# A change to a kernel

A Trainium2 kernel in Tile. Each change is traced through the code before it is run; then its result is given, and at the end why.

## The inputs

From the reference program:

~~~python
D_MODEL = 1024
BATCH = 1
SEQ = 512
DEPTH = 2
MIX_WIDTH = D_MODEL
S5_WIDTH = MIX_WIDTH // 2
S5_GROUP_DIM = 16
S5_GROUPS = S5_WIDTH // S5_GROUP_DIM
S5_STATE = 64
S5_DT_MIN = 1e-3
S5_DT_MAX = 1e-1
HG_WIDTH = MIX_WIDTH - S5_WIDTH
HG_HEADS = 4
HG_HEAD_DIM = HG_WIDTH // HG_HEADS
GLA_HEADS = 4
GLA_KEY_WIDTH = D_MODEL // 2
GLA_VALUE_WIDTH = D_MODEL
GLA_DK = GLA_KEY_WIDTH // GLA_HEADS
GLA_DV = GLA_VALUE_WIDTH // GLA_HEADS
GLA_GATE_RANK = 16
GLA_GATE_NORM = 16.0
CHUNK = 64
FFN_HIDDEN = -(-8 * D_MODEL // (3 * 256)) * 256
N_EVEN = (DEPTH + 1) // 2
N_ODD = DEPTH // 2
EVEN_IN = S5_WIDTH + 4 * HG_WIDTH
ODD_IN = 2 * GLA_KEY_WIDTH + 2 * GLA_VALUE_WIDTH
N_MOD = 6
EPS = 1e-6
kernel_name = "hybrid_s5_hgrn2_gla_adaln_block"
~~~

The reference program's inputs, by name, type and shape:

~~~text
x: float32 [1, 512, 1024]
c: float32 [1, 1024]
ada_w: float32 [2, 1024, 6144]
ada_b: float32 [2, 6144]
norm_mix_g: float32 [2, 1024]
norm_ffn_g: float32 [2, 1024]
ev_w_in: float32 [1, 1024, 2560]
ev_w_out: float32 [1, 1024, 1024]
s5_lam_re: float32 [1, 32, 64]
s5_lam_im: float32 [1, 32, 64]
s5_b_re: float32 [1, 32, 64, 16]
s5_b_im: float32 [1, 32, 64, 16]
s5_c_re: float32 [1, 32, 16, 64]
s5_c_im: float32 [1, 32, 16, 64]
s5_d: float32 [1, 512]
s5_log_step: float32 [1, 32]
s5_w_glu: float32 [1, 512, 512]
s5_b_glu: float32 [1, 512]
hg_lb_logits: float32 [3, 512]
hg_norm_g: float32 [1, 128]
od_w_in: float32 [1, 1024, 3072]
od_w_a1: float32 [1, 1024, 16]
od_w_a2: float32 [1, 16, 512]
od_b_a: float32 [1, 512]
gla_norm_g: float32 [1, 256]
od_w_out: float32 [1, 1024, 1024]
ffn_w1: float32 [2, 1024, 2816]
ffn_w3: float32 [2, 1024, 2816]
ffn_w2: float32 [2, 2816, 1024]
final_norm_g: float32 [1024]
~~~

## The kernel

This version passes the check below. Parts that the changes do not touch are left out, as marked.

~~~python
import math
from contextlib import ExitStack, nullcontext
import concourse.bass as bass
import concourse.tile as tile
from concourse import mybir
from concourse._compat import with_exitstack
F32 = mybir.dt.float32
F32R = mybir.dt.float32r
U32 = mybir.dt.uint32
U8 = mybir.dt.uint8
I32 = mybir.dt.int32
AF = mybir.ActivationFunctionType
ALU = mybir.AluOpType
AX = mybir.AxisListType
P = 128
D = 1024
T = 512
KT = D // P
NB = T // P
HID = 2816
S5W = 512
EPS = 1e-6
SLOTS = {"n": 4, "X": 4, "sc": 2, "r": 8, "s": 16, "t": 13}
TABLES = {
    AF.Silu: "silu_and_others", AF.Sin: "silu_and_others", AF.Sigmoid: "sigmoid_and_others",
    AF.Exp: "natural_log_exp_and_others", AF.Ln: "natural_log_exp_and_others",
    AF.Gelu_apprx_tanh: "gelu_apprx_tanh_and_others", AF.Sqrt: "sqrt_and_others",
}
TH = (slice(0, T // 2), slice(T // 2, T))
LEVELS = (1, 2, 4, 8, 16, 32, 64)
MAGIC = 12582912.0
TWO_PI = 6.2831850051879883
PI2_A = 6.28125
PI2_B = 0.0019350051879882812
PI2_C = 3.0199e-07
@with_exitstack
def trunk(
    ctx: ExitStack,
    tc: tile.TileContext,
    x, c, ada_w, ada_b, norm_mix_g, norm_ffn_g, ev_w_in, ev_w_out,
    s5_lam_re, s5_lam_im, s5_b_re, s5_b_im, s5_c_re, s5_c_im, s5_d, s5_log_step,
    s5_w_glu, s5_b_glu, hg_lb_logits, hg_norm_g, od_w_in, od_w_a1, od_w_a2, od_b_a,
    gla_norm_g, od_w_out, ffn_w1, ffn_w3, ffn_w2, final_norm_g,
    cst, lmask, out,
):
    nc = tc.nc
    x = x[0]
    out = out[0]
    cp = ctx.enter_context(tc.tile_pool(name="cp", bufs=1))
    wp = ctx.enter_context(tc.tile_pool(name="wp", bufs=3))
    xp = ctx.enter_context(tc.tile_pool(name="xp", bufs=1))
    hp = ctx.enter_context(tc.tile_pool(name="hp", bufs=2))
    tp = ctx.enter_context(tc.tile_pool(name="tp", bufs=1))
    ap = ctx.enter_context(tc.tile_pool(name="ap", bufs=2))
    sp = ctx.enter_context(tc.tile_pool(name="sp", bufs=4))
    pm = ctx.enter_context(tc.tile_pool(name="pm", bufs=4, space=bass.MemoryType.PSUM))
    pa = ctx.enter_context(tc.tile_pool(name="pa", bufs=2, space=bass.MemoryType.PSUM))
    def tt(name, tag, shape=(P, T), dtype=F32):
        return tp.tile(list(shape), dtype, tag=tag, name=name, bufs=SLOTS[tag])
    def sm(name, shape, dtype=F32, bufs=4):
        return sp.tile(list(shape), dtype, name=name, tag=name, bufs=bufs)
    def const(name, shape, dtype=F32):
        return cp.tile(list(shape), dtype, name=name, tag=name)
    def mm_ps(name, shape=(P, T)):
        return pm.tile(list(shape), F32, tag="mm", name=name)
    def ps_a(name, shape=(P, T)):
        return pa.tile(list(shape), F32, tag="a", name=name)
    def ps_b(name, shape=(P, T)):
        return pa.tile(list(shape), F32, tag="b", name=name)
    V, A, G, PE = nc.vector, nc.scalar, nc.gpsimd, nc.tensor
    def act(o, i, f, **kw):
        return A.activation(out=o, in_=i, func=f, **kw)
    table = {"set": None, "last": None}
    order = mybir.DependencyInfo(mybir.DependencyClass.NoSync, mybir.DependencyReason.DATA)
    def tact(o, i, f, **kw):
        def queue(new):
            if table["last"] is not None:
                tc.add_manual_dep(new.ins, table["last"].ins.name, order, reason="table sets in order")
            table["last"] = new
        if table["set"] != TABLES[f]:
            table["set"] = TABLES[f]
            queue(A.preload_act_table_set(TABLES[f]))
        ins = act(o, i, f, **kw)
        queue(ins)
        return ins
    def ttv(e, o, a, b, op):
        e.tensor_tensor(out=o, in0=a, in1=b, op=op)
    def tsv(e, o, a, s1, op0, s2=None, op1=None):
        if s2 is None:
            e.tensor_scalar(out=o, in0=a, scalar1=s1, scalar2=None, op0=op0)
        else:
            e.tensor_scalar(out=o, in0=a, scalar1=s1, scalar2=s2, op0=op0, op1=op1)
    def stt(o, a, s, b, op0, op1):
        V.scalar_tensor_tensor(out=o, in0=a, scalar=s, in1=b, op0=op0, op1=op1)
    cs = const("cs", [P, P + 2])
    nc.sync.dma_start(out=cs, in_=cst[:, 0 : P + 2])
    ident = cs[:, 0:P]
    gpar = cs[:, P : P + 2]
    rows2 = tt("rows2", "n", (32, P))
    nc.sync.dma_start(out=rows2[0:8, :], in_=c.rearrange("o (k p) -> (o k) p", p=P))
    xin = hp.tile([P, NB, D], F32, tag="h", name="xin", bufs=2)
    xtok = [xin[:, b, :] for b in range(NB)]
    for b in range(NB):
        nc.sync.dma_start(out=xtok[b], in_=x[b * P : (b + 1) * P, :])
    rows1 = tt("rows1", "n", (P, P))
    nc.sync.dma_start(out=rows1[0:96, :], in_=ada_b.rearrange("l (k p) -> (l k) p", p=P))
    nc.sync.dma_start(out=rows1[96:112, :], in_=norm_mix_g.rearrange("l (k p) -> (l k) p", p=P))
    nc.sync.dma_start(out=rows1[112:128, :], in_=norm_ffn_g.rearrange("l (k p) -> (l k) p", p=P))
    nc.scalar.dma_start(out=rows2[12:16, :], in_=s5_b_glu.rearrange("o (k p) -> (o k) p", p=P))
    nc.scalar.dma_start(out=rows2[16:28, :], in_=hg_lb_logits.rearrange("o (k p) -> (o k) p", p=P))
# ... lines 111 to 140 left out
    V.tensor_copy(out=cols2, in_=tps[:, 0:32])
    tact(cond, cols2[:, 0:8], AF.Silu)
    tps = ps_a("tps")
    PE.transpose(tps[:, 0:P], rows1, ident)
    V.tensor_copy(out=cols1, in_=tps[:, 0:P])
    def ada_loads():
        for l, pieces in later:
            n = 2 * len(pieces)
            r = P // n
            src = ada_w[l].rearrange("(k z r) n -> k r z n", z=2, r=r)
            for k in range(4 * n):
                wr = wp.tile([P, 2, T], F32, tag="ar", name=f"ar{l}{pieces[0]}{k}", bufs=2)
                for g in range(n):
                    c0 = pieces[g // 2] * D + g % 2 * T
                    nc.sync.dma_start(out=wr[g * r : g * r + r], in_=src[k, :, :, c0 : c0 + T])
                for j in range(2):
                    yield wr[:, j, :]
    def ada_run():
        loads = ada_loads()
        nxt = [next(loads) for _ in range(2)]
        for l, pieces in later:
            n = 2 * len(pieces)
            acc = ap.tile([P, T], F32, tag="acc", name=f"acc{l}{pieces[0]}", bufs=1)
            for k in range(8 * n):
                nxt.append(next(loads, None))
                w, c_ = nxt.pop(0), conds[n][:, k : k + 1]
                if k == 0:
                    ins = V.tensor_scalar(out=acc, in0=w, scalar1=c_, scalar2=None, op0=ALU.mult)
                else:
                    ins = V.scalar_tensor_tensor(out=acc, in0=w, scalar=c_, in1=acc, op0=ALU.mult, op1=ALU.add)
                tc.keep_in_program_order(ins)
                if k + 1 < 8 * n:
                    yield
            fp = ps_b(f"fold{l}{pieces[0]}")[:, 0 : 4 * n]
            for m in range(4):
                ins = PE.matmul(fp[:, m::4], lhsT=acc[:, m * P : (m + 1) * P], rhs=ind[n], start=True, stop=True)
                if m == 0:
                    tc.keep_in_program_order(ins)
            for j, i in enumerate(pieces):
                c0 = i * 8
                ttv(V, mod[:, l, c0 : c0 + 8], fp[:, j * 8 : j * 8 + 8], cols1[:, l * 48 + c0 : l * 48 + c0 + 8], ALU.add)
                if i in (1, 4):
                    g0 = 96 + (i // 4) * 16 + l * 8
                    stt(gsc[:, l * 2 + i // 4, :], mod[:, l, c0 : c0 + 8], 1.0, cols1[:, g0 : g0 + 8], ALU.add, ALU.mult)
                done.add((l, i))
            yield
    later = [(0, (2, 4)), (0, (3,)), (0, (5,)), (1, (1, 0)), (1, (2, 4)), (1, (3, 5))]
    done = {(0, 0), (0, 1)}
    ada = ada_run()
    def ada_steps():
        n, upto = pace
        for _ in range(n):
            if len(done) < 2 + upto:
                next(ada, None)
    def ada_need(*ps):
        while not done.issuperset(ps):
            next(ada)
    pace = [0, 0]
    xT = [xp.tile([P, T], F32, name=f"x{m}", tag=f"x{m}") for m in range(KT)]
    def wraw(src, nk, name, cols=P):
        raw = wp.tile([P, nk, cols], F32, tag="raw", name=f"raw_{name}", bufs=3)
        nc.sync.dma_start(out=raw, in_=src.rearrange("(k p) n -> p k n", p=P))
        return raw
    def wsplit(raw, nk, name, cols=P, e=nc.vector):
        hi = wp.tile([P, nk, cols], F32R, tag="whi", name=f"whi_{name}", bufs=3)
        act(hi, raw, AF.Copy)
        lo = wp.tile([P, nk, cols], F32R, tag="wlo", name=f"wlo_{name}", bufs=3)
        ttv(e, lo, raw, hi.bitcast(F32), ALU.subtract)
        return hi, lo
    def wload(src, nk, name, cols=P):
        w = wsplit(wraw(src, nk, name, cols), nk, name, cols)
        ada_steps()
        return w
    def split(e, src, name, th, tl):
        hi = tt(f"hi_{name}", th, dtype=F32R)
        lo = tt(f"lo_{name}", tl, dtype=F32R)
        act(hi, src, AF.Copy)
        ttv(e, lo, src, hi.bitcast(F32), ALU.subtract)
        return hi, lo
    def blocks(w, cols=slice(0, P)):
        return [tuple(z[:, k, cols] for z in w) for k in range(w[0].shape[1])]
    def proj(ps, ws, acts, ts=slice(0, T), ks=None):
        n = len(ws)
        for i, ((hi, lo), (ah, al)) in enumerate(zip(ws, acts, strict=True)):
            if ks and i not in ks:
                continue
            PE.matmul(ps, lhsT=hi, rhs=ah[:, ts], start=(i == 0), stop=False)
            PE.matmul(ps, lhsT=hi, rhs=al[:, ts], start=False, stop=False)
            ins = PE.matmul(ps, lhsT=lo, rhs=ah[:, ts], start=False, stop=(i == n - 1))
        return ins
    def proj_halves(todo, acts):
        for ts in TH:
            for ps, ws in todo:
                proj(ps[:, ts], ws, acts, ts)
    def proj_tok(src, acts, name):
        half = KT // 2
        ws = [wload(src[i * half * P : (i + 1) * half * P, :], half, f"{name}{i}", 2 * P) for i in range(2)]
        res = []
        for b0 in range(0, NB, 2):
            ps = mm_ps(f"{name}{b0}", (P, 2, 2 * P))
            for i in range(2):
                o = ps[:, i, :]
                s = slice((b0 + i) * P, (b0 + i + 1) * P)
                for k in range(KT):
                    ah, al = acts[k]
                    hi, lo = (z[:, k % half, :] for z in ws[k // half])
                    PE.matmul(o, lhsT=ah[:, s], rhs=hi, start=(k == 0), stop=False)
                    PE.matmul(o, lhsT=ah[:, s], rhs=lo, start=False, stop=False)
                    PE.matmul(o, lhsT=al[:, s], rhs=hi, start=False, stop=(k == KT - 1))
            res.append(ps)
        return res
    eps = const("eps", [P, 1])
    G.memset(eps, EPS)
    def inv_rms(name, ss, n, table=True):
        rs, t, v = (sm(f"{name}{i}", ss.shape) for i in ("rs", "nt", "nv"))
        if table:
            tact(rs, ss, AF.Sqrt, scale=1.0 / n, bias=eps)
        tsv(V, v, ss, 1.0 / n, ALU.mult, EPS, ALU.add)
        if table:
            V.reciprocal(out=rs, in_=rs)
        else:
            tsv(V, t.bitcast(I32), v.bitcast(I32), 1, ALU.logical_shift_right)
            tsv(V, rs.bitcast(I32), t.bitcast(I32), -1.0, ALU.mult, float(0x5F3759DF), ALU.add)
        for _ in range(1 if table else 3):
            ttv(V, t, rs, rs, ALU.mult)
            stt(t, t, -0.5, v, ALU.mult, ALU.mult)
            stt(rs, t, 1.5, rs, ALU.add, ALU.mult)
        return rs
    def norm_stats(name, z):
        ts, nb, pst, tag = TH[z], NB // 2, (ps_a, ps_b)[z], "nX"[z]
        sums = tt(f"na_{name}", tag, (P, 2, T // 2))
        for m in range(KT):
            sq = sums[:, m] if m < 2 else tt(f"nsq_{name}{m}", tag, (P, T // 2))
            act(sq, xT[m][:, ts], AF.Square)
            if 1 < m < KT - 1:
                i = int(m not in (2, 4))
                ttv(V if i and not z else G, sums[:, i], sums[:, i], sq, ALU.add)
        parts = [sums[:, 0], sums[:, 1], sq]
        ps = pst(f"nst_{name}", (P, nb + 1, P))
        rb, st = ps[:, 0:nb, :], ps[:, nb, 0:nb]
        for i, q in enumerate(parts):
            for b in range(nb):
                PE.matmul(st, lhsT=q[:, b * P : (b + 1) * P], rhs=eb[:, b, 0:nb],
# ... lines 284 to 290 left out
    def norm_parts(name):
        hh = hp.tile([P, KT, T], F32R, tag="h", name=f"hhi_{name}", bufs=2)
        hl = hp.tile([P, KT, T], F32R, tag="h", name=f"hlo_{name}", bufs=2)
        return [(hh[:, m, :], hl[:, m, :]) for m in range(KT)]
    def norm_out(xn, parts, q, l, base, m):
        hh, hl = parts[m]
        gain, shift = gsc[:, q, m : m + 1], mod[:, l, base + m : base + m + 1]
        act(hh, xn, AF.Identity, scale=gain, bias=shift)
        t = tt(f"ht{l}{m}", "t")
        stt(t, xn, gain, hh.bitcast(F32), ALU.mult, ALU.subtract)
        tsv(V, hl, t, shift, ALU.add)
    def norm_mod(q, l, base, name, parts, z):
        ada_need((l, base // 8), (l, base // 8 + 1))
        rb = norm_stats(f"{name}{z}", z)
        ts = TH[z]
        for m in range(KT):
            hh, hl = (i[:, ts] for i in parts[m])
            shift = mod[:, l, base + m : base + m + 1]
            hf = tt(f"hf_{name}{z}{m}", "nX"[z], (P, T // 2))
            stt(hf, rb, gsc[:, q, m : m + 1], xT[m][:, ts], ALU.mult, ALU.mult)
            act(hh, hf, AF.Identity, bias=shift)
            stt(hl, hf, shift, hh.bitcast(F32), ALU.add, ALU.subtract)
    def ada_first_loads(half):
        tags = iter("s" * 15 + "n")
        ws = []
        for k in range(KT):
            for i in (1, 0):
                w = tt(f"ar0{i}{half}{k}", next(tags))
                nc.sync.dma_start(out=w, in_=ada_w[0, k * P : (k + 1) * P, i * D + half * T : i * D + half * T + T])
                ws.append(w)
        return ws
    def after(ins):
        return tc.issue_after(ins.ins) if ins is not None else nullcontext()
    def ada_first(half, ws, rows=(), n=KT):
# ... lines 325 to 343 left out
        rsb = tt(f"rsb{half}", "sc")[0:1, :]
        act(rsb, row, AF.Copy)
        with after(last):
            for m in range(4):
# ... lines 348 to 360 left out
    def residual(ps, m, l, i, ts=slice(0, T)):
        ada_need((l, i))
        gate = mod[:, l, 8 * i + m : 8 * i + m + 1]
        stt(xT[m][:, ts], ps, gate, xT[m][:, ts], ALU.mult, ALU.add)
# ... lines 365 to 369 left out
    V.tensor_copy(out=msk, in_=mrow)
    def core(os, name, Q, K, F, vw, dv, tag, pst, nw):
# ... lines 372 to 380 left out
        tot, t0 = F, 0
        for li, b in enumerate(LEVELS):
            n = T // (2 * b)
            qv, kv = (z.rearrange("p (n b) -> p n b", b=2 * b) for z in (e0, K))
# ... lines 385 to 399 left out
            if b == 64:
                act(sc[0:64, :, 64:], ps[0:64], AF.Copy)
            else:
                V.copy_predicated(
# ... lines 404 to 413 left out
        kt = tt(f"kT_{name}", "X", (P, 3, P))
        act(kt, ps, AF.Copy)
        st = [None]
        for w in range(3):
# ... lines 418 to 421 left out
            S = S2[:, w * dv % (2 * P) :][:, 0:dv]
# ... lines 423 to 436 left out
    def in_step(*runs):
        runs = list(runs)
        while runs:
            runs = [r for r in runs if next(r, runs) is not runs]
    def head_out(name, os, gate, dv, rtag, pst, table):
        res = [tuple(tt(f"{i}_y_{name}{v}", rtag, dtype=F32R) for i in ("hi", "lo")) for v in range(dv // P)]
        def run():
            for po, ws in os:
# ... lines 445 to 450 left out
                rs = inv_rms("h", ss, dv, table)
                for i, w in enumerate(ws):
                    stt(y[:, i, :], po[:, i, :], rs[:, i : i + 1], gate(w), ALU.mult, ALU.mult)
                for v, (hi, lo) in enumerate(res):
                    ps = pst(f"yT_{name}{v}{ws[0]}", (P, n * P))
                    for i in range(n):
                        PE.transpose(ps[:, i * P : (i + 1) * P], y[:, i, v * P : (v + 1) * P], ident)
                    act(hi[:, ts], ps, AF.Copy)
                    ttv(V, lo[:, ts], ps, hi[:, ts].bitcast(F32), ALU.subtract)
                yield
        return res, run()
    def lower_bounds():
# ... lines 463 to 467 left out
        for i in range(3):
            ttv(V, z[1 + i], lg_[i], z[0], ALU.subtract)
            tact(z[1 + i], z[1 + i], AF.Exp)
        ttv(V, z[4], z[1], z[2], ALU.add)
        ttv(V, z[4], z[4], z[3], ALU.add)
        V.reciprocal(out=z[4], in_=z[4])
# ... lines 474 to 478 left out
    def s5_params():
        A_, B_ = prow[:, 2, :], prow[:, 3, :]
        tact(lsrow, lsrow, AF.Exp)
        db = lsrow.unsqueeze(2).to_broadcast([16, 2, 64])
        for i in range(2):
# ... lines 484 to 490 left out
        V.tensor_copy(out=pc[:, 0:64], in_=ps[:, 0:64])
        V.tensor_copy(out=pc[0:32, 64:80], in_=ps[0:32, 64:80])
        lr, li, a, b = (pc[:, i * 16 : (i + 1) * 16] for i in range(4))
        s = const("s5s", [P, 24, 16])
        n, r, sh, ch, sb, cm, ea, p, em, m, e1r, e1i, t0, t1, den, cr, ci, fr, rho, fh, fl, t2 = (s[:, i, :] for i in range(22))
        tact(ea, a, AF.Exp)
        tact(rho, a, AF.Exp, scale=4.0)
        lbs.append(lower_bounds())
        tsv(V, n, b, 1.0 / (2 * math.pi), ALU.mult, MAGIC, ALU.add)
        tsv(V, n, n, MAGIC, ALU.subtract)
        tsv(V, t0, n, PI2_A, ALU.mult)
        ttv(V, r, b, t0, ALU.subtract)
        tsv(V, t0, n, PI2_B, ALU.mult)
        ttv(V, r, r, t0, ALU.subtract)
        tsv(V, t0, n, PI2_C, ALU.mult)
        ttv(V, r, r, t0, ALU.subtract)
        tsv(V, fr, r, 4.0 / (2 * math.pi), ALU.mult)
        tsv(V, t2, fr, MAGIC, ALU.add, MAGIC, ALU.subtract)
        ttv(V, fr, fr, t2, ALU.subtract)
        fr_r = const("s5fr", [P, 16], F32R)
        V.tensor_copy(out=fr_r, in_=fr)
        V.tensor_copy(out=fh, in_=fr_r.bitcast(F32))
        ttv(V, fl, fr, fh, ALU.subtract)
        tact(sh, r, AF.Sin, scale=0.5)
        act(t1, r, AF.Abs)
        tact(ch, t1, AF.Sin, scale=-0.5, bias=hpic)
        ttv(V, sb, sh, ch, ALU.mult)
        tsv(V, sb, sb, 2.0, ALU.mult)
# ... lines 519 to 527 left out
        V.copy_predicated(out=em, mask=mk, data=p)
# ... lines 529 to 535 left out
        V.reciprocal(out=den, in_=den)
# ... lines 537 to 541 left out
        ttv(V, t1, e1r, li, ALU.mult)
        ttv(V, t0, t0, t1, ALU.subtract)
        ttv(V, ci, t0, den, ALU.mult)
        L = const("s5L", [P, 2, 16, 5])
# ... lines 546 to 548 left out
        V.tensor_copy(out=L[:, 1, :, 1], in_=e1i)
        for k in range(2, 5):
            i, j = k // 2, k - k // 2
            ttv(V, t0, L[:, 0, :, i], L[:, 0, :, j], ALU.mult)
            ttv(V, t1, L[:, 1, :, i], L[:, 1, :, j], ALU.mult)
            ttv(V, L[:, 0, :, k], t0, t1, ALU.subtract)
            ttv(V, t0, L[:, 0, :, i], L[:, 1, :, j], ALU.mult)
            ttv(V, t1, L[:, 1, :, i], L[:, 0, :, j], ALU.mult)
            ttv(V, L[:, 1, :, k], t0, t1, ALU.add)
        return L, cr, ci, rho, fh, fl, pc
    def s5_in_out_loads():
        bn = wp.tile([P, 2, 16, 16], F32, tag="ar", name="bn", bufs=2)
        cn = wp.tile([P, 2, 4, 2, 64], F32, tag="ar", name="cn", bufs=2)
        for i, src in enumerate((s5_b_re, s5_b_im)):
            nc.sync.dma_start(out=bn[:, i], in_=src[0].rearrange("(j g) p h -> (g p) j h", g=2))
        for i, src in enumerate((s5_c_re, s5_c_im)):
            for g in range(2):
                nc.sync.dma_start(out=cn[:, i, :, g, :], in_=src[0].rearrange("(q g) h p -> (g h) q p", g=8))
        return [bn[:, i] for i in range(2)], cn
    def s5_in_out(prm, bn, cn):
# ... lines 569 to 571 left out
        for i in range(2):
# ... lines 573 to 575 left out
            ttv(G, v, bn[1 - i], cib, ALU.mult)
            ttv(G, u, u, v, ALU.add if i else ALU.subtract)
            bb.append(u)
        Cc = const("s5c", [P, 2, 16, 16])
        for i in range(2):
# ... lines 581 to 584 left out
            ps = ps.rearrange("p q j g h -> p (q j) g h")
            for g, hs in enumerate(halves):
                act(Cc[hs, i], ps[hs, :, g, :], AF.Copy, scale=1.0 - 2.0 * i)
        return bb, Cc
    zeros = {}
    def zeroed(name):
        if name not in zeros:
            zeros[name] = tt(f"{name}z", "s", (P, 4, 4, 32))
            G.memset(zeros[name], 0.0)
        return zeros[name]
    def s5_mats(q):
        L, pc = prm[0], prm[6]
        bb, Cc = bc
        js = slice(q * 4, q * 4 + 4)
        def cmul(xr, xi, k0, neg, name):
            sh = [P, 4, 4, 16]
            xr, xi = (z.unsqueeze(2).to_broadcast(sh) for z in (xr, xi))
            lr, li = (L[:, z, js, k0 : k0 + 4].unsqueeze(3).to_broadcast(sh) for z in (0, 1))
            t = [tt(f"{name}{q}{z}", "s", (P, 2, 4, 4, 16)) for z in "ab"]
            ttv(G, t[0][:, 0], xr, lr, ALU.mult)
            ttv(G, t[0][:, 1], xi, li, ALU.mult)
            ttv(G, t[0][:, 0], t[0][:, 0], t[0][:, 1], ALU.add if neg else ALU.subtract)
            ttv(G, t[1][:, 0], xi, lr, ALU.mult)
            ttv(G, t[1][:, 1], xr, li, ALU.mult)
            ttv(G, t[1][:, 0], t[1][:, 0], t[1][:, 1], ALU.subtract if neg else ALU.add)
            dst = [zeroed(f"{name}d{i}") for i in range(2)]
            for i in range(2):
                for g, hs in enumerate(halves):
                    act(dst[i][hs, :, :, g * 16 : g * 16 + 16], t[i][hs, 0], AF.Copy)
            return [z.rearrange("p j k c -> p j (k c)") for z in dst]
        B = cmul(bb[0][:, js, :], bb[1][:, js, :], 0, False, "B")
        W = cmul(Cc[:, 0, js, :], Cc[:, 1, js, :], 1, True, "W")
        mp = ps_b(f"M{q}", (P, 4, 16))
        for j in range(4):
            for i in range(2):
                PE.matmul(mp[:, j, :], lhsT=B[i][:, j, :], rhs=Cc[:, i, q * 4 + j, :], start=(i == 0), stop=(i == 1))
        mv = sm("s5M", [P, 4, 2, 16], bufs=1)
        ttv(V, mv, mp.unsqueeze(2).to_broadcast([P, 4, 2, 16]),
            gpar.unsqueeze(1).unsqueeze(3).to_broadcast([P, 4, 2, 16]), ALU.mult)
        mv = mv.rearrange("p j g h -> p j (g h)")
        Km = zeroed("K")
        dk = sm("dk", [32, 4, 32], bufs=1)
        ttv(V, dk, ident[0:32, 0:32].unsqueeze(1).to_broadcast([32, 4, 32]),
            pc[0:32, 64 + q * 4 : 68 + q * 4].unsqueeze(2).to_broadcast([32, 4, 32]), ALU.mult)
        ttv(V, dk, mv[0:32], dk, ALU.add)
        for k in range(4):
            for s in range(4 - k):
                r = 3 - s
                act(Km[32 * r : 32 * r + 32, :, s + k, :], dk if k == 0 else mv[32 * k : 32 * k + 32], AF.Copy)
        Wn = []
        for i in range(2):
            ps = ps_b(f"wnp{q}{i}", (P, 4, P))
            for j in range(4):
                PE.transpose(ps[:, j, :], B[i][:, j, :], ident)
            w = tt(f"wn{q}{i}", "s", (P, 4, P))
            act(w, ps, AF.Copy)
            Wn.append(w)
        return Km, Wn, W
    def s5_tables(q):
        fh, fl = prm[4:6]
        js = slice(q * 4, q * 4 + 4)
        shp = [P, 4, P]
        cb = cidx.unsqueeze(1).to_broadcast(shp)
        ph = tt(f"ph{q}", "r", shp)
        cosT = tt(f"cos{q}", "r", shp)
        ttv(G, ph, fh[:, js].unsqueeze(2).to_broadcast(shp), cb, ALU.mult)
        tsv(V, cosT, ph, MAGIC, ALU.add, MAGIC, ALU.subtract)
        ttv(G, ph, ph, cosT, ALU.subtract)
        ttv(G, cosT, fl[:, js].unsqueeze(2).to_broadcast(shp), cb, ALU.mult)
        ttv(G, ph, ph, cosT, ALU.add)
        tsv(V, ph, ph, 0.5, ALU.min, -0.5, ALU.max)
        act(cosT, ph, AF.Abs)
        tact(cosT, cosT, AF.Sin, scale=-TWO_PI, bias=hpic)
        tact(ph, ph, AF.Sin, scale=TWO_PI)
        return cosT, ph
    def s5_block(q, uT, mats, rot):
        rho = prm[3]
        Km, Wn, (Wr, Wi) = mats
        cosT, sinT = rot
        shp = [P, 4, P]
        U = tt(f"U{q}", "X" if q < 3 else "s", (P, 4, P))
        for j in range(4):
            for s in range(4):
                r = 3 - s
                V.tensor_copy(out=U[32 * r : 32 * r + 32, j, :], in_=uT[32 * j : 32 * j + 32, s:T:4])
        vps = []
        for i in range(2):
            ps = ps_b(f"vps{q}{i}", (P, 4, P))
            for j in range(4):
                PE.matmul(ps[:, j, :], lhsT=Wn[i][:, j, :], rhs=U[:, j, :], start=True, stop=True)
            vps.append(ps)
        t = [tt(f"rz{q}{z}", "s", shp) for z in "abcd"]
        ttv(V, t[0], vps[0], cosT, ALU.mult)
        ttv(V, t[1], vps[1], sinT, ALU.mult)
        ttv(V, t[2], vps[1], cosT, ALU.mult)
        ttv(V, t[3], vps[0], sinT, ALU.mult)
        ttv(V, t[0], t[0], t[1], ALU.add)
        ttv(G, t[2], t[2], t[3], ALU.subtract)
        z = [t[1], t[3]]
        for i in range(2):
            for j in range(4):
                V.tensor_tensor_scan(
                    out=z[i][:, j, :], data0=rho[:, q * 4 + j : q * 4 + j + 1].to_broadcast([P, P]),
                    data1=t[2 * i][:, j, :], initial=0.0, op0=ALU.mult, op1=ALU.add)
        ttv(V, t[0], z[0], cosT, ALU.mult)
        ttv(G, t[2], z[1], sinT, ALU.mult)
        ttv(V, t[0], t[0], t[2], ALU.subtract)
        ttv(V, z[0], z[0], sinT, ALU.mult)
        ttv(G, z[1], z[1], cosT, ALU.mult)
        ttv(V, z[0], z[0], z[1], ALU.add)
        yp = ps_b(f"yp{q}", (P, 4, P))
        for j in range(4):
            PE.matmul(yp[:, j, :], lhsT=Km[:, j].rearrange("p t c -> p (t c)"), rhs=U[:, j, :], start=True, stop=False)
            PE.matmul(yp[:, j, 1:], lhsT=Wr[:, j, :], rhs=t[0][:, j, 0 : P - 1], start=False, stop=False)
            PE.matmul(yp[:, j, 1:], lhsT=Wi[:, j, :], rhs=z[0][:, j, 0 : P - 1], start=False, stop=True)
        yf = tt(f"yf{q}", "r")
        for j in range(4):
            for s in range(4):
                act(yf[32 * j : 32 * j + 32, s:T:4], yp[32 * s : 32 * s + 32, j, :], AF.Copy)
        return yf
    def s5_glu(yf):
        wg = []
        for i in range(2):
            w = wsplit(wraw(s5_w_glu[0, i * 2 * P : (i + 1) * 2 * P, :], 2, f"wg{i}", T), 2, f"wg{i}", T, V)
            wg += [tuple(z[:, k, :] for z in w) for k in range(2)]
        yr = [split(V, y, f"yr{k}", "s", "s") for k, y in enumerate(yf)]
        res = []
        for m in range(4):
            ps = mm_ps(f"glu{m}")
            proj(ps, [tuple(z[:, m * P : (m + 1) * P] for z in w) for w in wg], yr)
            y = tt(f"ys{m}", "s")
            tact(y, ps, AF.Sigmoid, bias=cols2[:, 12 + m : 13 + m])
            ttv(G, y, y, yf[m], ALU.mult)
            res.append(split(V, y, f"ys{m}", "s", "s"))
        return res
    def ffn(l, h, then):
        w1, w3, w2 = ffn_w1[l], ffn_w3[l], ffn_w2[l]
        nh = HID // P
        t0 = 0
        for part, n in enumerate((12, 10)):
            gs = []
            for t in range(t0, t0 + n):
                pace[:] = 2 * int(part > 0 or t > 1), 10
                cs_ = slice(t * P, (t + 1) * P)
                ups = []
                for i, w in ((1, w1), (3, w3)):
                    w = wload(w[:, cs_], KT, f"f{i}_{l}{t}")
                    ups.append(((mm_ps if t else (ps_a, ps_b)[i // 3])(f"f{i}_{l}{t}"), blocks(w)))
                    if t:
                        proj(*ups[-1], h)
                if not t:
                    proj_halves(ups, h)
                (pa_, _), (pb_, _) = ups
                g = tt(f"g{l}{t}", "n")
                tact(g, pa_, AF.Silu)
                ttv(V, g, g, pb_, ALU.mult)
                gs.append(split(V, g, f"g{l}{t}", "s", "t"))
            rows = slice(t0 * P, (t0 + n) * P)
            nm = KT - 2 * part
            for m in range(nm):
                ws = []
                for i in range(2):
                    r0 = (t0 + i * n // 2) * P
                    ws += blocks(wload(w2[r0 : r0 + n // 2 * P, m * P : (m + 1) * P], n // 2, f"c{l}{part}{m}{i}"))
                ps = mm_ps(f"f2_{l}{part}{m}")
                proj(ps, ws, gs)
                residual(ps, m, l, 5)
                if part:
                    then(m, None)
            t0 += n
        ws = []
        for k in range(0, n, 2):
            r0 = (t0 - n + k) * P
            raw = wp.tile([P, 2, 2 * P], F32, tag="raw", name=f"raw_d{l}{k}", bufs=3)
            nc.sync.dma_start(out=raw, in_=w2[r0 : r0 + 2 * P, nm * P :].rearrange("(k p) n -> p k n", p=P))
            w = split(V, raw.rearrange("p k n -> p (k n)"), f"d{l}{k}", *("rr" if k < 8 else "tt"))
            ws += [tuple(q[:, j * 2 * P : (j + 1) * 2 * P] for q in w) for j in range(2)]
        for z, ts in enumerate(TH):
            for m in range(nm, KT):
                ps = mm_ps(f"f2_{l}{m}{z}", (P, T // 2))
                c = slice((m - nm) * P, (m - nm + 1) * P)
                proj(ps, [tuple(q[:, c] for q in w) for w in ws], gs, ts)
                residual(ps, m, l, 5, ts)
                then(m, z)
    def out_first(w, ys, l):
        n = len(ys)
        for m in range(KT):
            ws = wload(w[0 : n * P, m * P : (m + 1) * P], n, f"o{l}{m}")
            ps = mm_ps(f"op{l}{m}")
            proj(ps, blocks(ws), ys)
            residual(ps, m, l, 2)
    def out_rest(w, ys, l, then):
        n = len(ys)
        ws = []
        for k in range(n):
            raw = wp.tile([P, D], F32, tag="raw", name=f"raw_or{l}{k}", bufs=3)
            nc.sync.dma_start(out=raw, in_=w[D - (n - k) * P : D - (n - k - 1) * P, :])
            ws.append([split(V, raw[:, i * T : (i + 1) * T], f"or{l}{k}{i}", "s", "s") for i in range(D // T)])
        for z, ts in enumerate(TH):
            for m in range(0, KT, 2):
                ps = mm_ps(f"or{l}{m}{z}", (P, 2, T // 2))
# ... lines 786 to 791 left out
    def then_norm(q, l, base, name, res):
        res += norm_parts(name)
        def then(m, z):
            if m == KT - 1 and z is not None:
                norm_mod(q, l, base, name, res, z)
        return then
# ... lines 798 to 803 left out
    raw = [wraw(us[q], KT, f"u{q}") for q in range(2)]
# ... lines 805 to 813 left out
    xn = hp.tile([P, NB, D], F32, tag="h", name="xn", bufs=2)
# ... lines 815 to 818 left out
    for m in range(KT):
        ps = mm_ps(f"xps{m}")
        for b in range(NB):
            PE.transpose(ps[:, b * P : (b + 1) * P], xtok[b][:, m * P : (m + 1) * P], ident)
        act(xT[m], ps, AF.Copy)
    for b in range(NB):
        if b % 2:
            act(xn[:, b, :], xtok[b], AF.Copy, scale=xrs[:, b : b + 1])
        else:
            tsv(V, xn[:, b, :], xtok[b], xrs[:, b : b + 1], ALU.mult)
    h = norm_parts("m0")
    xns = []
    for m in range(KT):
# ... lines 832 to 836 left out
        else:
            xns.append(tt(f"xnT{m}", "t"))
            act(xns[-1], ps, AF.Copy)
    ups = [mm_ps(f"u{q}") for q in range(4)]
    wu = [blocks(wsplit(raw[0], KT, "u0", e=G))]
# ... lines 842 to 844 left out
    def u_part(q, ks):
        def run(ins):
            with after(ins):
                return proj(ups[q], wu[q], h, ks=ks)
        return run
# ... lines 850 to 858 left out
    for i in range(2):
        w = split(V, raw[3][:, 4 * i : 4 * i + 4, :].rearrange("p k n -> p (k n)"), f"u3{i}", "t", "t")
        wu[3] += blocks([z.rearrange("p (k n) -> p k n", n=P) for z in w])
    u_part(3, range(4))(fold1)
    tps = ps_b("tps")
    for n in (2, 4):
        PE.transpose(tps[:, 8 * n : 16 * n], crow[n].rearrange("k g p -> k (g p)"), ident[0 : 8 * n, 0 : 8 * n])
        tact(conds[n], tps[:, 8 * n : 16 * n], AF.Silu)
    bc = s5_in_out(prm, *bcl)
    for q in range(4):
        proj(ups[q], wu[q], h, ks=second)
    rot = [s5_tables(q) for q in range(4)]
    ng = const("ng", [P, 2 * P])
    hng = ng[:, 0:P]
    nc.scalar.dma_start(out=hng, in_=hg_norm_g.partition_broadcast(P).rearrange("p o n -> p (o n)"))
    def tok_tiles(src, name, f, tag):
        os = [tt(f"{name}{i}s", tag, (P, 2, 2 * P)) for i in range(2)]
        f(os, proj_tok(src, h, name))
        return os
    def keep(os, pss):
        for o, ps in zip(os, pss):
            act(o, ps, AF.Copy)
    def hg_gate(os, pss):
        for o, ps in zip(os, pss):
            tact(o, ps, AF.Sigmoid)
            ttv(V, o, o, ps, ALU.mult)
            o4 = o.rearrange("p w (g n) -> p (w g) n", g=2)
            ttv(G, o4, o4, hng.unsqueeze(1).to_broadcast([P, 4, P]), ALU.mult)
    def hg_fq(hd):
        c0 = S5W + hd * P
        hi, lo = wload(win[:, c0 : c0 + P], KT, f"hq{hd}")
        psq = mm_ps(f"hq{hd}")
        proj(psq, blocks((hi, lo)), h)
        c0 = S5W + 512 + hd * P
        hi, lo = wload(win[:, c0 : c0 + P], KT, f"hf{hd}")
        ps = (ps_a if hd < 2 else mm_ps)(f"hf{hd}")
        proj(ps, blocks((hi, lo)), h)
        Q = tt(f"hq{hd}", "t")
        K = tt(f"hk{hd}", "t")
        lg = tt(f"lg{hd}", "t")
        tact(Q, psq, AF.Sigmoid)
        tact(lg, ps, AF.Sigmoid)
        tact(K, ps, AF.Sigmoid, scale=-1.0)
        ttv(V, Q, Q, psq, ALU.mult)
        tsv(V, K, K, oml[:, hd : hd + 1], ALU.mult)
        tsv(V, lg, lg, oml[:, hd : hd + 1], ALU.mult, lb[:, hd : hd + 1], ALU.add)
        return Q, K, lg
    def hg_v(pr):
        c0 = S5W + 2 * 512 + pr * 2 * P
        return tok_tiles(win[:, c0 : c0 + 2 * P], f"hv{pr}", keep, "t")
    def hg_g(pr):
        c0 = S5W + 3 * 512 + pr * 2 * P
        return tok_tiles(win[:, c0 : c0 + 2 * P], f"hg{pr}", hg_gate, "n")
    def hg_core(hd, os, fq, vt, pst):
        cs_ = slice((hd % 2) * P, (hd % 2 + 1) * P)
        return core(os, f"h{hd}", *fq, lambda w: vt[w // 2][:, w % 2, cs_], P, "t", pst, 4 if hd < 2 else 2)
    def hg_out(hd, os, gt, pst):
        cs_ = slice((hd % 2) * P, (hd % 2 + 1) * P)
        return head_out(f"h{hd}", os, lambda w: gt[w // 2][:, w % 2, cs_], P, "r", pst, hd > 1)
    def hg_outs(*runs):
        in_step(*(r for _, r in runs))
        return sum((res for res, _ in runs), [])
    yfs = []
    heads = []
    mats = [s5_mats(0)]
    def s5_next():
        q = len(yfs)
        yfs.append(s5_block(q, ups[q], mats[q], rot[q]))
        if q < 3:
            mats.append(s5_mats(q + 1))
    def gelu():
        for y in yfs:
            tact(y, y, AF.Gelu_apprx_tanh)
    os = [[] for _ in range(4)]
    pace[:] = 3, 3
    s5_next()
    fq0 = hg_fq(0)
    s5_next()
    v0 = hg_v(0)
    fq1 = hg_fq(1)
    s5_next()
    g0 = hg_g(0)
    in_step(hg_core(0, os[0], fq0, v0, ps_a), hg_core(1, os[1], fq1, v0, ps_a))
    s5_next()
    v1 = hg_v(1)
    fq2 = hg_fq(2)
    heads += hg_outs(hg_out(0, os[0], g0, ps_a), hg_out(1, os[1], g0, ps_a))
    gelu()
    fq3 = hg_fq(3)
    pace[0] = 8
    g1 = hg_g(1)
    ys = s5_glu(yfs)
    in_step(hg_core(2, os[2], fq2, v1, ps_a), hg_core(3, os[3], fq3, v1, ps_b))
    heads += hg_outs(hg_out(2, os[2], g1, ps_a), hg_out(3, os[3], g1, ps_b))
    out_first(ev_w_out[0], ys + heads[:2], 0)
    a1 = tt("a1", "X", (P, KT, 16))
    nc.sync.dma_start(out=a1, in_=od_w_a1[0].rearrange("(k p) n -> p k n", p=P))
    a1r = const("a1r", [P, KT, 32], F32R)
    act(a1r[:, :, 0:16], a1, AF.Copy)
    ttv(V, a1r[:, :, 16:32], a1, a1r[:, :, 0:16].bitcast(F32), ALU.subtract)
    a2 = tt("a2", "n", (96, 512))
    for i in range(6):
        nc.sync.dma_start(out=a2[16 * i : 16 * i + 16, :], in_=od_w_a2[0])
    a2r = tt("a2r", "X", (96, 512), F32R)
    act(a2r, a2, AF.Copy)
    ttv(V, a2r[64:96, :], a2[64:96, :], a2r[64:96, :].bitcast(F32), ALU.subtract)
    h = []
    out_rest(ev_w_out[0], heads[2:], 0, then_norm(1, 0, 24, "f0", h))
    h1 = []
    ffn(0, h, then_norm(2, 1, 0, "m1", h1))
    h = h1
    win = od_w_in[0]
    def gla_qk(hd, i):
        c0 = 512 * i + hd * P
        w = wload(win[:, c0 : c0 + P], KT, f"g{'qk'[i]}{hd}")
        return (mm_ps if hd or i else ps_b)(f"g{'qk'[i]}{hd}"), blocks(w)
    qk = [gla_qk(0, i) for i in range(2)]
    ps = ps_a("ga1")
    for ts in TH:
        for k in range(KT):
            for i, z in enumerate(h[k]):
                PE.matmul(ps[0:32, ts], lhsT=a1r[:, k, :], rhs=z[:, ts], start=(k + i == 0), stop=(k + i == KT))
        for p, ws in qk:
            proj(p[:, ts], ws, h, ts)
    ga = tt("ga", "X", dtype=F32R)
    for i in (0, 64):
        act(ga[i : i + 32, :], ps[0:32, :], AF.Copy)
    ttv(V, ga[32:64, :], ps[0:32, :], ga[0:32, :].bitcast(F32), ALU.subtract)
    gng = ng
    nc.scalar.dma_start(out=gng, in_=gla_norm_g.partition_broadcast(P).rearrange("p o n -> p (o n)"))
    def gla_gate(os, pss):
        for o, ps in zip(os, pss):
            tact(o, ps, AF.Silu)
            ttv(G, o, o, gng.unsqueeze(1).to_broadcast([P, 2, 2 * P]), ALU.mult)
    heads = []
    for hd in range(4):
# ... lines 995 to 1001 left out
        tsv(V, zt, ps, bcol, ALU.add, 0.0, ALU.min)
        tact(lg, lg, AF.Exp, scale=-1.0)
        tact(lg, lg, AF.Ln, bias=1.0)
        ttv(V, lg, zt, lg, ALU.subtract)
        tact(lg, lg, AF.Exp, scale=1.0 / 16.0)
        Q, K = (tt(f"g{i}{hd}", tag) for i in "qk")
        for i, z in enumerate((Q, K)):
            ps, w = qk[i] if hd == 0 else gla_qk(hd, i)
            if hd:
                proj(ps, w, h)
            act(z, ps, AF.Copy, scale=(P ** -0.5, 1.0)[i])
        c0 = 1024 + hd * 256
        vt = tok_tiles(win[:, c0 : c0 + 2 * P], f"gv{hd}", keep, tag)
        c0 = 2048 + hd * 256
        gt = tok_tiles(win[:, c0 : c0 + 2 * P], f"gr{hd}", gla_gate, tag)
        os = []
        in_step(core(os, f"g{hd}", Q, K, lg, lambda w, vt=vt: vt[w // 2][:, w % 2, :], 2 * P, tag, pst, 2))
        if hd == 3:
            out_first(od_w_out[0], heads, 1)
        heads += hg_outs(head_out(f"g{hd}", os, lambda w, gt=gt: gt[w // 2][:, w % 2, :], 2 * P, "r" if hd < 2 else tag, pst, hd == 3))
    h = []
    out_rest(od_w_out[0], heads[6:], 1, then_norm(3, 1, 24, "f1", h))
# ... lines 1024 to 1028 left out
    def finish(m, z):
        if "x" not in fin:
            fin["x"] = hp.tile([P, NB, D], F32, tag="h", name="xfin", bufs=2)
        bs = range(NB) if z is None else range(z * NB // 2, (z + 1) * NB // 2)
        n, s = len(bs), slice(bs[0], bs[-1] + 1)
        ps = ps_a(f"fin{m}{z}", (P, n, P))
        for i, b in enumerate(bs):
            PE.transpose(ps[:, i, :], xT[m][:, b * P : (b + 1) * P], ident)
        sq = tt(f"fsq{m}{z}", "n", (P, n, P))
        g = fg[m // 4][:, m % 4 * P : m % 4 * P + P]
        if m < KT - 1 or z is None:
# ... lines 1040 to 1042 left out
            return
        for i, b in enumerate(bs):
            act(sq[:, i, :], ps[:, i, :], AF.Square, accum_out=fss[:, m, b : b + 1])
        ss = sm("fs", [P, n])
        V.tensor_reduce(out=ss, in_=fss[:, :, s].rearrange("p m b -> p b m"), op=ALU.add, axis=AX.X)
        rs = inv_rms("f", ss, D)
        for i, b in enumerate(bs):
            ob = wp.tile([P, D], F32, tag=("raw", "ar")[z], name=f"ob{b}", bufs=3 - z)
            q = (nc.sync, nc.scalar)[i % 2 * z]
            for c in (slice(0, D // 2), slice(D // 2, m * P)):
                xb = fin["x"][:, b, c]
                if c.start or not z and i:
                    act(ob[:, c], xb, AF.Copy, scale=rs[:, i : i + 1])
                else:
                    tsv(V, ob[:, c], xb, rs[:, i : i + 1], ALU.mult)
# ... lines 1058 to 1063 left out
_INS = ['x', 'c', 'ada_w', 'ada_b', 'norm_mix_g', 'norm_ffn_g', 'ev_w_in', 'ev_w_out',
# ... lines 1065 to 1067 left out
def _constants():
    import numpy as np
    p = np.arange(P)
    cst = np.zeros((P, 2 * P + 2), np.float32)
    cst[:, 0:P] = np.eye(P)
    cst[:, P] = (p // 16) % 2 == 0
    cst[:, P + 1] = (p // 16) % 2 == 1
    cst[:, P + 2 :] = p[None, :]
    cols = np.arange(64)
    lm = [((p[:, None] // (2 * b) == cols[None, :] // b) & (p[:, None] % (2 * b) < b)) for b in LEVELS]
    return cst, np.concatenate(lm, axis=1).astype(np.float32)
def kernel(**inputs):
# ... lines 1080 to 1087 left out
    for name, a in named:
        arrays[f"in_{name}_dram"] = a
        args.append(nc.dram_tensor(f"in_{name}_dram", a.shape, mybir.dt.from_np(a.dtype), kind="ExternalInput").ap())
    args.append(nc.dram_tensor("out_dram", (1, T, D), F32, kind="ExternalOutput").ap())
    with tile.TileContext(nc, schedule_with_timeline_sim=True) as tc:
        trunk(tc, *args)
    r = run_bass_kernel_spmd(nc, [arrays], core_ids=[0])
    return r.results[0]["out_dram"]
~~~

## The check

Each version is built for the chip and then run in the instruction-level simulator with its race detector on. The run must end, and the outputs must be finite and agree with the reference within bounds. A version can fail by a data race, a semaphore race, a deadlock, NaN or inf, wrong values, a read of memory that it has not written, or a refusal by the build. The simulator fills memory that was never written with NaN and refuses most reads of bytes that still belong to an earlier tile. Tile gives a tile its slot at its first write; tiles of one tag take their slots in the order in which the code first writes them, while other ready work may be reordered; a deadlock over slots is found when the kernel is built.

## Change 1, to the kernel above

~~~diff
--- before.py
+++ after.py
@@ -662,11 +662,11 @@
         Km, Wn, (Wr, Wi) = mats
         cosT, sinT = rot
         shp = [P, 4, P]
+        ud = tt(f"ud{q}", "s", (P, 4, P))
+        act(ud, uT.rearrange("p (n s) -> p s n", s=4), AF.Copy)
         U = tt(f"U{q}", "X" if q < 3 else "s", (P, 4, P))
-        for j in range(4):
-            for s in range(4):
-                r = 3 - s
-                V.tensor_copy(out=U[32 * r : 32 * r + 32, j, :], in_=uT[32 * j : 32 * j + 32, s:T:4])
+        for r in range(4):
+            nc.scalar.dma_start(out=U[32 * r : 32 * r + 32], in_=ud[:, 3 - r, :].rearrange("(j c) n -> c j n", c=32))
         vps = []
         for i in range(2):
             ps = ps_b(f"vps{q}{i}", (P, 4, P))
@@ -697,11 +697,12 @@
             PE.matmul(yp[:, j, :], lhsT=Km[:, j].rearrange("p t c -> p (t c)"), rhs=U[:, j, :], start=True, stop=False)
             PE.matmul(yp[:, j, 1:], lhsT=Wr[:, j, :], rhs=t[0][:, j, 0 : P - 1], start=False, stop=False)
             PE.matmul(yp[:, j, 1:], lhsT=Wi[:, j, :], rhs=z[0][:, j, 0 : P - 1], start=False, stop=True)
-        yf = tt(f"yf{q}", "r")
-        for j in range(4):
-            for s in range(4):
-                act(yf[32 * j : 32 * j + 32, s:T:4], yp[32 * s : 32 * s + 32, j, :], AF.Copy)
-        return yf
+        yo = tt(f"yo{q}", "s", (P, 4, P))
+        act(yo, yp, AF.Copy)
+        yd = tt(f"yd{q}", "r", (P, 4, P))
+        for s in range(4):
+            nc.scalar.dma_start(out=yd[:, s, :].rearrange("(j c) n -> c j n", c=32), in_=yo[32 * s : 32 * s + 32])
+        return yd
     def s5_glu(yf):
         wg = []
         for i in range(2):
@@ -927,8 +928,9 @@
         if q < 3:
             mats.append(s5_mats(q + 1))
     def gelu():
-        for y in yfs:
-            tact(y, y, AF.Gelu_apprx_tanh)
+        for q, yd in enumerate(yfs):
+            yfs[q] = tt(f"yf{q}", "r")
+            tact(yfs[q].rearrange("p (n s) -> p s n", s=4), yd, AF.Gelu_apprx_tanh)
     os = [[] for _ in range(4)]
     pace[:] = 3, 3
     s5_next()
~~~

### Trace

1. The diff, hunk by hunk.
 - Hunk 1, `s5_block` input: sixteen `V.tensor_copy` from `uT` (PSUM, `ups[q]`) into `U` become one ScalarE copy into new `ud{q}` (tag "s", [128,4,128] fp32, 2 KiB per partition) and four `nc.scalar.dma_start` into `U[32r:32r+32]`.
 - Hunk 2, `s5_block` output: sixteen ScalarE copies from `yp` into `yf{q}` (tag "r") become one copy into `yo{q}` (tag "s"), then four DMAs into `yd{q}` (tag "r", 2 KiB). `yd` is returned.
 - Hunk 3, `gelu`: the in-place `tact(y, y, ...)` becomes a new tile `yf{q}` (tag "r", 2 KiB) written from `yd`.
 - No semaphores are written by hand. No PSUM tag changes.

2. Index check of hunk 1. `ud[p, s, n] = uT[p, 4n + s]`. The old code put `uT[32j + c, s::4]` into `U[32r + c, j, :]` with r = 3 - s. The new DMA reads `ud[:, 3 - r, :]` viewed as c, j, n. For r = 0 it takes s = 3, for r = 2 it takes s = 1, and for r = 3 it takes s = 0. Read as flat indexing, the source for (c, j, n) is `ud[32j + c, 3 - r, n]`, the same value as before, and all 128 partitions of `U` get written.

3. Is that source view addressed as the rearrange suggests? Dim 0 is c (one partition step, 32 long), dim 1 is j with a step of 32 partitions. The Trainium skill's page on DMA warns that an SBUF-side pattern whose non-leading dim steps whole partitions builds and runs but mis-addresses: the DGE takes partitions from dim 0 only and applies later steps inside the row. For j = 1 the step would be 32 rows along the same partition, outside `ud`. The same form appears as the destination in hunk 2, `yd[:, s, :].rearrange("(j c) n -> c j n", c=32)`. So by that page there is a real run-time fault on the chip. Whether the simulator follows the flat reading or the chip's is not stated.

4. Index check of hunk 2. `yp[32s + c, j, n]` goes to `yd[32j + c, s, n]` under the flat reading. Hunk 3 writes `yf[p, 4n + s]` from `yd[p, s, n]`, giving `yf[32j + c, 4n + s] = yp[32s + c, j, n]`, which is the old layout. Names agree: `yfs` holds `yd` until `gelu` replaces each entry, and `s5_glu(yfs)` is called after `gelu()`. The last partial question, whether the loop rebinding skips an entry, closes with `for q, yd in enumerate(yfs)`: assigning element q does not alter the length.

5. Tag "s" (16 slots). Persistent: `Bd0`, `Bd1`, `Wd0`, `Wd1`, `K` = 5. `wn{q}0`, `wn{q}1` = 2. In a block: `ud` 1, `rz` 4, `yo` 1, and for q = 3 also `U3` 1. At most 14 when all of these are counted together. The four cmul temporaries `Ba, Bb, Wa, Wb` of `s5_mats(q)` are read last by the `act(dst...)` copies, which do not wait on the block. No cycle here.

6. Tag "r" (`SLOTS["r"] = 8`), run by hand in first-write order. `rot = [s5_tables(q) for q in range(4)]` writes `ph0, cos0, ..., ph3, cos3`: 8 tiles, full.
 - Trip q = 0: `yd0` needs a slot. The last readers of `cos0` and `ph0` are `ttv(G, z[1], z[1], cosT, ...)` and `ttv(V, z[0], z[0], sinT, ...)`, both before the `yp` matmuls and independent of `yd0`. Two slots come free, `yd0` takes one; live 7.
 - Trip q = 1: `ph1` and `cos1` are released, `yd1` enters; live 6.
 - Trip q = 3: after all tables are dead, `yd0..yd3` remain; live 4.

7. Next first writes on "r", in code order. After the fourth `s5_next()` come `v1`, `fq2`, then `heads += hg_outs(hg_out(0, ...), hg_out(1, ...))`. `hg_out` passes rtag "r" and dv = P, and `head_out` builds `tuple(tt(f"{i}_y_{name}{v}", rtag, ...) for i in ("hi", "lo")) for v in range(dv // P)`: one v, two tiles per head. Two heads give 4 tiles, written by `act(hi[:, ts], ps, AF.Copy)` and `ttv(V, lo[:, ts], ...)`. Live: 4 `yd` + 4 = 8, full.

8. Then `gelu()`. In the earlier version it wrote in place and asked for no slot, so 8 sufficed. Now its first trip asks for `yf0`, a ninth tile. Which of the eight can be released first?
 - `yd0`: its last reader is `tact(yfs[0]..., yd, AF.Gelu_apprx_tanh)`, the very instruction that makes the first write of `yf0`. Its release waits on that instruction.
 - `yd1..yd3`: read by the GELUs that write `yf1..yf3`, whose first writes on tag "r" come after `yf0`'s in code order. The `tact` chain also puts them later.
 - The hi/lo tiles of heads 0 and 1: read by `out_first(ev_w_out[0], ys + heads[:2], 0)`, which runs `proj(ps, blocks(ws), ys)` over `ys` first. `ys` comes from `s5_glu(yfs)`, which reads `yf0..yf3`.
 Every release depends on `yf0` being written, and `yf0` waits for a release.

9. Could another order escape? First writes on one tag follow code order, so `yf0` cannot go ahead of the head tiles. If `out_first`'s head matmuls were hoisted, they still accumulate in one bank behind `start=(i == 0)` on the `ys` blocks, and TensorE matmuls run in order. The partly omitted lines of `head_out` and `core` can only add users of "r" between these points, since the printed lines already fill all eight. Tiles are 2 KiB each, so size plays no part: the limit is the count `bufs=SLOTS[tag]`.

10. Remaining place: the operands of the new ScalarE copies. `act(ud, uT...)` reads PSUM with a 16-byte step and writes SBUF fp32; `act(yo, yp, ...)` reads one bank. Both are legal for ScalarE. The DMAs touch SBUF only, issued from ACT, no cast, so HWDGE rules on dtype are met.

11. Weighing. Two faults stand: the partition-stepping DMA views of step 3, which the skill describes as building but mis-addressing when run, and the slot cycle of steps 7 and 8. The cycle holds on every schedule and is met while the kernel is being built, before any DMA runs. The forecast is a deadlock over the slots of tag "r" at `yf0` in `gelu`; a refusal of the DMA pattern during tracing is the lesser possibility.

Verdict before the run: it deadlocks (chance of passing: 3 in 100).

### Result

The version deadlocked.

~~~text
DeadlockException: Deadlock detected!
Tile yf0_2228 (needed by I-2230, InstActivation from kernel.py::72) is waiting for a slot of tag 'r' of pool 'tp' (bufs=8); all of that tag's slots are held by hi_y_h00_2160, hi_y_h10_2162, lo_y_h00_2161, lo_y_h10_2163, yd0_895, yd1_1117, yd2_1467, yd3_1925.
Tile whi_o01_2882 (needed by I-2883, InstActivation from kernel.py::72) is waiting for a slot of tag 'whi' of pool 'wp' (bufs=3); all of that tag's slots are held by whi_o00_2856, whi_wg0_2465, whi_wg1_2471.
Tile ar052_3597 (needed by I-3598, InstDMACopy from kernel.py::155) is waiting for a slot of tag 'ar' of pool 'wp' (bufs=2); all of that tag's slots are held by ar050_2342, ar051_3561.
Tile raw_o04_2958 (needed by I-2959, InstDMACopy from kernel.py::202) is waiting for a slot of tag 'raw' of pool 'wp' (bufs=3); all of that tag's slots are held by raw_o01_2880, raw_o02_2906, raw_o03_2932.
If the tiles on a line above must be live at the same time, raise bufs= for their tag or give some of them another tag.
  line 1094, in kernel: with tile.TileContext(nc, schedule_with_timeline_sim=True) as tc:
~~~

## Trying a fix

Steps 7 and 8 found this: `yf0_2228` asks for a ninth of tag 'r' `bufs=8`, held by `yd0_895` to `yd3_1925` and the four head tiles. GELU must again run in place, with tokens reordered in `s5_glu`. Step 3's partition-stepping DMA views are also mended.

~~~diff
--- before.py
+++ after.py
@@ -667,5 +667,6 @@
         U = tt(f"U{q}", "X" if q < 3 else "s", (P, 4, P))
         for r in range(4):
-            nc.scalar.dma_start(out=U[32 * r : 32 * r + 32], in_=ud[:, 3 - r, :].rearrange("(j c) n -> c j n", c=32))
+            for j in range(4):
+                nc.scalar.dma_start(out=U[32 * r : 32 * r + 32, j, :], in_=ud[32 * j : 32 * j + 32, 3 - r, :])
         vps = []
         for i in range(2):
@@ -702,5 +703,6 @@
         yd = tt(f"yd{q}", "r", (P, 4, P))
         for s in range(4):
-            nc.scalar.dma_start(out=yd[:, s, :].rearrange("(j c) n -> c j n", c=32), in_=yo[32 * s : 32 * s + 32])
+            for j in range(4):
+                nc.scalar.dma_start(out=yd[32 * j : 32 * j + 32, s, :], in_=yo[32 * s : 32 * s + 32, j, :])
         return yd
     def s5_glu(yf):
@@ -709,5 +711,5 @@
             w = wsplit(wraw(s5_w_glu[0, i * 2 * P : (i + 1) * 2 * P, :], 2, f"wg{i}", T), 2, f"wg{i}", T, V)
             wg += [tuple(z[:, k, :] for z in w) for k in range(2)]
-        yr = [split(V, y, f"yr{k}", "s", "s") for k, y in enumerate(yf)]
+        yr = [split(V, y.rearrange("p s n -> p (s n)"), f"yr{k}", "s", "s") for k, y in enumerate(yf)]
         res = []
         for m in range(4):
@@ -715,6 +717,7 @@
             proj(ps, [tuple(z[:, m * P : (m + 1) * P] for z in w) for w in wg], yr)
             y = tt(f"ys{m}", "s")
-            tact(y, ps, AF.Sigmoid, bias=cols2[:, 12 + m : 13 + m])
-            ttv(G, y, y, yf[m], ALU.mult)
+            yv = y.rearrange("p (n s) -> p s n", s=4)
+            tact(yv, ps.rearrange("p (s n) -> p s n", s=4), AF.Sigmoid, bias=cols2[:, 12 + m : 13 + m])
+            ttv(G, yv, yv, yf[m], ALU.mult)
             res.append(split(V, y, f"ys{m}", "s", "s"))
         return res
@@ -929,7 +932,6 @@
             mats.append(s5_mats(q + 1))
     def gelu():
-        for q, yd in enumerate(yfs):
-            yfs[q] = tt(f"yf{q}", "r")
-            tact(yfs[q].rearrange("p (n s) -> p s n", s=4), yd, AF.Gelu_apprx_tanh)
+        for y in yfs:
+            tact(y, y, AF.Gelu_apprx_tanh)
     os = [[] for _ in range(4)]
     pace[:] = 3, 3
~~~

In-place GELU needs no slot, so tag 'r' stops at four `yd` and four head tiles, exactly 8. The GLU matmuls keep columns in s, n order, and the Sigmoid writes `y` back in token order, so values should agree. Each DMA now moves one block of 32 partitions, 16 per direction and block. The remaining risks are a fault hidden behind the deadlock, the tighter count of tag 's', and shape handling of the new views; passing is likely. Chance of passing: 85 in 100.

The patched version passed the check.

The build now orders everything and the outputs agree, so the patch cures the slot cycle; it was not run on a chip. It gives up the GELU that reorders, and uses four times as many DMAs. No run tested the slot fix without the DMA hunks of the patch, so no run shows whether the check needed them. "GELU must again run in place" is too strong: the message also offers more `bufs` or another tag.

## Why change 1 failed

Tiles of one tag get their slots in the order of their first writes. A first write on a full tag can proceed only if a holder can be released without it. In the passing kernel `tact(y, y, AF.Gelu_apprx_tanh)` wrote into a tile that already had its slot, so a full tag did no harm there.

The waits on 'whi', 'raw' and 'ar' are likely backlog behind the first line.

On a chip. The build stops while the instructions are being ordered, so no program exists and nothing reaches a chip.

The trace in hindsight. Steps 7 and 8 decided it, and they hold: the message lists the holders that they counted. Step 9 allowed for left-out lines of `head_out` and `core`; the holder list shows no other tile of the tag.

The first run settles step 11's lesser doubt: tracing did not refuse the DMA views, since instructions were already being ordered. The fault of step 3, partition steps in a later dimension, was never executed. The patched version does not have it: every DMA of the two rewritten loops moves 32 consecutive partitions, taken from dim 0 on both sides.

To carry over. When an in-place operation becomes one that writes a new tile, count the live tiles of the new tile's tag at that first write. If they fill the tag, check whether any holder can be released without that write.
